# A change to a kernel

A Trainium2 kernel in raw Bass. Each change is traced through the code before it is run; then its result is given, and at the end why.

## The inputs

From the reference program:

~~~python
D_MODEL = 1024
BATCH = 1
SEQ = 1024
DEPTH = 1
GLA_HEADS = 4
GLA_DK = D_MODEL // 16
GLA_DV = D_MODEL // 8
GLA_RANK = 16
GLA_GATE_NORM = 16.0
ML_HEADS = 4
ML_DK = D_MODEL // 16
ML_DV = D_MODEL // 8
ML_CONV = 4
S5_GROUP = 16
S5_WIDTH = D_MODEL // 2
S5_GROUPS = S5_WIDTH // S5_GROUP
S5_STATE = 64
S5_DT_MIN = 0.001
S5_DT_MAX = 0.1
CHUNK = 64
FFN_HIDDEN = ((8 * D_MODEL + 767) // 768) * 256
N_BRANCH = 3
RMS_EPS = 1e-6
IN_SIZES = (
    GLA_HEADS * GLA_DK,
    GLA_HEADS * GLA_DK,
    GLA_HEADS * GLA_DV,
    GLA_RANK,
    GLA_HEADS * GLA_DV,
    ML_HEADS * ML_DK,
    ML_HEADS * ML_DK,
    ML_HEADS * ML_DV,
    ML_HEADS,
    ML_HEADS,
    ML_HEADS * ML_DV,
    S5_WIDTH,
    N_BRANCH * D_MODEL,
)
IN_DIM = sum(IN_SIZES)
DEPTH_2 = 2
MEM_LEN = 256
HEAD_DIM = 64
N_MIX_HEADS = D_MODEL // HEAD_DIM
N_MEM_HEADS = 4
N_TOK_HEADS = N_MIX_HEADS - N_MEM_HEADS
TOK_WIDTH = N_TOK_HEADS * HEAD_DIM
MEM_WIDTH = N_MEM_HEADS * HEAD_DIM
Q_LORA = 384
def setup_inputs(seed=0):
    out = dict(first_inputs(seed))
    for name, value in second_inputs(seed + 1).items():
        if name != "x":
            out[name + "_2"] = value
    return out
def setup_inputs(seed=0):
    import zlib
    import numpy as np
    out = dict(_drawn_inputs(seed))
    spreads = {}
    factors = {'ml_conv_b': 6.677,
     'ml_i_b': 7.322,
     's5_lam_re': 200.0,
     's5_glu_b': 8.0,
     'branch_gate_b': 8.0,
     'mla_q_norm_2': 8.0,
     'mla_kv_norm_2': 8.0,
     'lru_conv_b_2': 20.096,
     'lru_b_rgate_2': 64.0,
     'lru_b_igate_2': 56.961,
     'ln_g_2': 40.268,
     'ln_b_2': 21.52}
    for name, (base, spread) in spreads.items():
        noise = np.random.default_rng([zlib.crc32(name.encode()), seed]).standard_normal(out[name].shape)
        drawn = base * np.exp(spread * noise) if base else spread * noise
        out[name] = jnp.asarray(drawn.astype(out[name].dtype))
    for name, factor in factors.items():
        out[name] = (out[name] * factor).astype(out[name].dtype)
    return out
~~~

## The kernel

This version passes the check below. Parts that the changes do not touch are left out, as marked.

~~~python
import math
from contextlib import ExitStack
import numpy as np
import concourse.bass as bass
from concourse import mybir
F32 = mybir.dt.float32
F32R = mybir.dt.float32r
I32 = mybir.dt.int32
BF16 = mybir.dt.bfloat16
ACT = mybir.ActivationFunctionType
ALU = mybir.AluOpType
AX = mybir.AxisListType
P = 128
D = 1024
T = 1024
DT = D // P
HALF = 512
CH = T // P
RING = 4
# ... lines 20 to 26 left out
HEADS = 4
DK = 64
FFN = 2816
FT = FFN // P
# ... lines 31 to 33 left out
QK = 96
EPS = 1e-6
# ... lines 36 to 41 left out
    at = 0
# ... lines 43 to 54 left out
    at = 0
# ... lines 56 to 62 left out
    def __init__(self, sem, n=0):
        self.sem, self.n = sem, n
    def at(self, k):
        return self.sem, self.n + k
class Link:
    def __init__(self, eng, count):
        self.eng, self.count, self.k, self.i, self.per = eng, count, 0, None, 0
# ... lines 70 to 82 left out
class Part:
    def __init__(self, sp=None, pe=None, act=None, dve=None, pool=None):
        self.sp, self.pe, self.act, self.dve, self.pool = sp, pe, act, dve, pool
        self.left = ()
# ... lines 87 to 90 left out
        first = min(waiting, key=lambda w: w[:2])
        yield first[0]
        at = next(first[2], None)
# ... lines 94 to 102 left out
def build(nc, a):
    ctx = ExitStack()
    with ctx:
        names = {}
        spans = []
        def sb_in(scope, name, shape, dt=F32, high=False):
# ... lines 109 to 128 left out
        def split_in(scope, name, n, cols=T, high=False):
# ... lines 130 to 133 left out
        def sem_again(name):
            return spare.pop(0) if spare else sem(name)
        def over(counts):
            for count, times in counts:
                spare.append(Count(count.sem, count.n + times))
        ps = ctx.enter_context(nc.psum_tensor("ps", [P, 8, HALF], F32))
# ... lines 140 to 145 left out
        mod = sb("mod", [P, 48])
        fold = sb("fold", [P, 32])
        act0 = sb("act0", [P, 8])
        def V(name, j=0, n=1):
            at = VEC[name][0]
            return vec[:, at + j:at + j + n]
# ... lines 152 to 154 left out
        ident, ones = C("ident"), C("ones")
# ... lines 156 to 159 left out
        act_free = sem("act_free")
# ... lines 161 to 204 left out
        def linear(nm, kt, rhs, plan, emit, own=None, ntok=T, split_to=None, aside=None,
                   aside_act=None):
# ... lines 207 to 345 left out
        def token_major(chunks, cols, kt, lhs, dest, aside=None, aside_act=None):
# ... lines 347 to 403 left out
            def on_act(act, link):
                for n in slots:
                    yield 0.2
                    round_slot(act, None, n, 0)
            def on_pool(pool, link):
                for n in slots:
                    yield 1.4
                    rest_of_slot(pool, None, n, 0)
# ... lines 412 to 464 left out
        PAIRS = ((4, 5), (6, 7))
# ... lines 466 to 472 left out
        def dense(at, nm, kt, rhs, plan, emit, banks, pace=1.0, store=None, jobs=None, needs=None, due=None,
# ... lines 474 to 563 left out
            def on_pool(pool, link):
                for sl in range(slots - keep):
                    yield time_of[slot_at[sl]] + 1.4
                    rest_of_slot(pool, None, s0 + sl + RING, slots)
# ... lines 568 to 573 left out
            def on_sp(sp):
# ... lines 575 to 583 left out
        def dense_tokens(at, lhs, dest, banks, pace=1.0, store=None):
            s0, base = stream["slot"], pe_done.n
            step = 3 * MM * pace
            jobs = []
# ... lines 588 to 597 left out
            def on_pe(pe):
# ... lines 599 to 632 left out
            def on_pool(pool, link):
                for sl in range(RING):
                    yield slot_time(sl) + 1.4
                    rest_of_slot(pool, None, s0 + sl + RING, RING)
# ... lines 637 to 643 left out
            def on_sp(sp):
# ... lines 645 to 649 left out
        half_narrow, half_stat, half_root, half_diag, half_spread = (sem("half_narrow"), sem("half_stat"), sem("half_root"),
                                                             sem("half_diagonal"), sem("half_spread"))
        def statistic(at, total, ready, banks, width, dg, st, root=True):
# ... lines 653 to 660 left out
            def on_pe(pe):
# ... lines 662 to 670 left out
                flat = dg.rearrange("p c j -> p (c j)")
# ... lines 672 to 674 left out
            def diagonal():
                nc.vector.tensor_tensor(dg, ident.unsqueeze(1).broadcast_to([P, chunks, P]),
                                        st[:, 1].unsqueeze(2).broadcast_to([P, chunks, P]), ALU.mult
                                        ).then_inc(half_diag.sem, 1)
# ... lines 679 to 691 left out
            def on_act(act, link):
                yield at + 1.8
                act.wait_ge(half_stat.sem, ss)
                nc.scalar.activation(st[:, 1], st[:, 0], ACT.Sqrt).then_inc(half_root.sem, 1)
# ... lines 696 to 698 left out
        tokens = lambda h: slice(h * HALF, (h + 1) * HALF)
        LATE_HALVES = [(u, (0, 1)) for u in range(4)] + [(u, (h,)) for h in range(2) for u in range(4, 8)]
        EARLY_HALVES = [(u, (h,)) for h in range(2) for u in range(4)]
        def split_block(n, src, parts, mul=None, func=None):
# ... lines 703 to 758 left out
        x0 = sb_in(x0_scope, "x0", [P, DT, T], high=True)
        h_scope = ctx.enter_context(ExitStack())
        H = split_in(h_scope, "h", DT)
# ... lines 762 to 770 left out
        def pick_group(g, pick, bank, picked, link):
            nc.vector.tensor_tensor(pick, ps[:, bank, 0:P].rearrange("p (j i) -> p j i", i=32),
                                    own_row[:].unsqueeze(1).broadcast_to([P, 4, 32]), ALU.mult).then_inc(picked[0].sem, 1)
# ... lines 774 to 781 left out
        from_h = moving(H)
# ... lines 783 to 790 left out
        with ExitStack() as scope:
            ada_w = sb_over("ada_w", [P, ADA_RING, 2, HALF], F32, q_at)
            pick = sb_in(scope, "ada_pick", [P, 4, 32])
            sq = sb_in(scope, "norm1_sq", [P, 2, HALF])
            total = sb_in(scope, "norm1_total", [P, T])
            dg = sb_in(scope, "norm1_diag", [P, 2, HALF // P, P])
            st = sb_in(scope, "norm1_stat", [P, 2, 2, HALF // P])
            silu_s, wide_s, picked, fold_s, ada_done = (sem("ada_silu"), sem("ada_wide"), sem("ada_picked"),
                                                        sem("ada_folded"), sem("ada_done"))
            x_s = [sem(f"x0_loaded{i}") for i in range(4)]
            sq_s, acc_s, scaled_s, biased_s, hi_s, lo_dve_s, lo_pool_s = (
# ... lines 802 to 807 left out
            def modulation():
                def on_sp(sp):
# ... lines 810 to 818 left out
                def on_pe(pe):
# ... lines 820 to 827 left out
                def on_act(act, link):
# ... lines 829 to 833 left out
                    nc.scalar.activation(act0[:, 1:2], act0[:, 1:2], ACT.Copy).then_inc(act_free.sem, 8)
# ... lines 835 to 850 left out
            def first_slots():
                def on_sp(sp):
# ... lines 853 to 857 left out
                def on_act(act, link):
                    for n in range(RING):
                        yield split_at(n) - 1.4
                        round_slot(act, None, n, 0)
                def on_pool(pool, link):
                    for n in range(RING + 8):
                        yield split_at(n)
                        rest_of_slot(pool, None, n, 0)
                return Part(on_sp, None, on_act, None, on_pool)
            def squares():
                quarters = [(2 * h + k, h, t) for h in range(2) for k in range(2) for t in range(4 * k, 4 * k + 4)]
                def on_sp(sp):
                    for i in range(4):
                        yield X(i)
                        where = slice(4 * (i % 2), 4 * (i % 2) + 4), tokens(i // 2)
                        sp.dma_start(x0[:, where[0], where[1]], a["x"][:, where[0], where[1]]).then_inc(x_s[i].sem, 16)
                def on_act(act, link):
                    for i, h, t in quarters:
# ... lines 876 to 879 left out
                        if t >= 3:
                            act.wait_ge(acc_s.sem, n - 2)
                        elif h and t:
                            act.wait_ge(acc_s.sem, 7)
                        nc.scalar.activation(sq[:, t % 2] if t else total[:, tokens(h)], x0[:, t, tokens(h)], ACT.Square
                                             ).then_inc(sq_s.sem, 1)
                def on_dve(dve, link):
                    for i, h, t in quarters:
                        if t:
                            yield X(i) + 8.0 + 0.8 * (t % 4)
                            dve.wait_ge(sq_s.sem, 8 * h + t + 1)
                            if t > 1:
                                dve.wait_ge(acc_s.sem, 7 * h + t - 1)
                            nc.vector.tensor_tensor(total[:, tokens(h)], total[:, tokens(h)], sq[:, t % 2], ALU.add
                                                    ).then_inc(acc_s.sem, 1)
                return Part(on_sp, None, on_act, on_dve)
            def normed(h, A, ready, bank):
                cols = tokens(h)
                def on_dve(dve, link):
                    for t in range(10):
                        yield A + 1.2 * t
                        n = 8 * h + t
                        if t < 8:
# ... lines 903 to 908 stand in the diff
                            dve.wait_ge(hi_s.sem, n - 1)
                            if n == 2:
                                dve.wait_ge(kv_t.sem, 8)
                            nc.vector.scalar_tensor_tensor(H[1][:, t - 2, cols], x0[:, t - 2, cols], mod[:, t - 2:t - 1],
                                                           H[0][:, t - 2, cols].bitcast(F32), ALU.add, ALU.subtract
                                                           ).then_inc(lo_dve_s.sem, 1)
                def on_act(act, link):
                    for t in range(8):
                        yield A + 1.2 * t + 0.8
                        n = 8 * h + t
                        act.wait_ge(scaled_s.sem, n + 1)
                        if t % 2 == 0:
                            nc.scalar.activation(H[0][:, t, cols], x0[:, t, cols], ACT.Identity, bias=mod[:, t:t + 1]
                                                 ).then_inc(hi_s.sem, 1)
                        else:
                            nc.scalar.activation(x0[:, t, cols], x0[:, t, cols], ACT.Identity, bias=mod[:, t:t + 1]
                                                 ).then_inc(biased_s.sem, 1)
                            act.wait_ge(biased_s.sem, n // 2 + 1)
                            nc.scalar.activation(H[0][:, t, cols], x0[:, t, cols], ACT.Copy).then_inc(hi_s.sem, 1)
                def on_pool(pool, link):
                    for t in range(1, 8, 2):
# ... lines 930 to 934 left out
                        nc.gpsimd.tensor_tensor(H[1][:, t, cols], x0[:, t, cols], H[0][:, t, cols].bitcast(F32),
                                                ALU.subtract).then_inc(lo_pool_s.sem, 1)
                return Part(None, None, on_act, on_dve, on_pool)
            memT = sb_over("mem_in", [P, DT, MEM], F32, h_lo_at)
            MT = (sb_over("mem_parts_hi", [P, DT, MEM], F32R, h_lo_at + 8 * T),
                  sb_over("mem_parts_lo", [P, DT, MEM], F32R, h_lo_at + 16 * T))
# ... lines 941 to 944 left out
            def memory_keys():
                def on_sp(sp):
# ... lines 947 to 957 left out
                def on_pe(pe):
# ... lines 959 to 1026 left out
            for h in range(2):
                at = X(2 * h + 1) + 12.0
                root = statistic(at, total[:, tokens(h)], [(acc_s.sem, 7 * h + 7)], (2 + h,), D, dg[:, h], st[:, h])
# ... lines 1030 to 1034 left out
            def there(k, h):
                waits = [((lo_pool_s if k % 2 else lo_dve_s).sem, 4 * h + k // 2 + 1)]
# ... lines 1037 to 1043 left out
            heads_in = dense(N0 + 6.0, 5, 8, from_h, ["act", "act", "dve", "dve", "act"], emit, PAIRS,
                             jobs=[(u, (h,)) for h in range(2) for u in range(4)] + [(4, (0, 1))], needs=there,
                             due={0: N0 + 6.0, 1: N0 + 16.0})
# ... lines 1047 to 1053 left out
        def late_modulation(scope, at, pace):
# ... lines 1055 to 1057 left out
            done, picked = sem_again("ada_late_done"), sem_again("ada_late_picked")
            n_late = ADA_SLOTS - ADA_EARLY
            L = lambda n: at + pace * n
            def on_sp(sp):
                for n in range(n_late):
                    yield L(n - 2) + 0.6
                    if n >= 2:
                        sp.wait_ge(*done.at(n - 1))
                    sp.dma_start(slots[:, n % 2].rearrange("p k m -> p (k m)"), a["ada"][ADA_EARLY + n]
                                 ).then_inc(full[n % 2].sem, 16)
            def on_pe(pe):
                for n in range(n_late):
                    yield L(n)
                    if n % 4 == 0 and n >= 8:
                        pe.wait_ge(*picked.at(n // 4 - 1))
                    pe.wait_ge(*full[n % 2].at(16 * (n // 2 + 1)))
                    modulate(n, slots[:, n % 2], n // 4 % 2, done)
            def on_dve(dve, link):
                for g in range(n_late // 4):
                    yield L(4 * g + 3) + 1.2
                    dve.wait_ge(*done.at(4 * g + 4))
                    pick_group(g + ADA_EARLY // 4, pick[:], g % 2, (picked, picked.n + g + 1), link)
                link(nc.vector.tensor_tensor(mod[:, 16:48], mod[:, 16:48], V("ada_b", 16, 32), ALU.add))
                folded(enumerate([("post1_w", 16), ("pre2_w", 32), ("post2_w", 40)], 1), link)
# ... lines 1082 to 1122 left out
        def gate_to_memory(at, b, outbox, banks, pace, keep=0):
            def emit(e, link, m, cols, tile, src):
                return nc.scalar.activation(tile, src, ACT.Sigmoid, bias=V("gate_b", 8 * b + m))
            part = dense(at, 8, 8, from_h, ["act"] * 8, emit, banks, pace, (outbox, lambda m: gates_out[b][:, m]),
                         keep=keep)
            gates_written[b] = part.written
            return part
        def merge_part(at, n, b, parts, scope, outbox, banks, pace=1.0, split_to=None, jobs=None, needs=None):
# ... lines 1131 to 1182 left out
        with ExitStack() as s2:
# ... lines 1184 to 1194 left out
            diag_t, diag_s = sem("gla_diag"), sem("gla_diag_taken")
# ... lines 1196 to 1207 left out
            def scores():
                def on_pe(pe):
# ... lines 1210 to 1381 left out
                                                          sem("gla_spread"), sem("gla_normed"))
# ... lines 1383 to 1505 left out
                    def diagonal(h):
                        if h >= 2:
                            dve.wait_ge(spread_t.sem, h - 1)
                        nc.vector.tensor_tensor(dg[:, h % 2], ident.unsqueeze(1).broadcast_to([P, CH, P]),
                                                st[:, 1, h * CH:(h + 1) * CH].unsqueeze(2).broadcast_to([P, CH, P]),
                                                ALU.mult).then_inc(diag_s.sem, 1)
# ... lines 1512 to 1553 left out
                def on_act(act, link):
                    for m in range(4):
                        yield gate.end * (m + 1) / 4 + 3.5
                        act.wait_ge(gated_s.sem, m + 1)
                        nc.scalar.activation(YP[0][:, m], Y[:, m], ACT.Copy).then_inc(hi_s.sem, 1)
# ... lines 1559 to 1582 left out
                def on_act(act, link):
                    for m, (out, *_) in enumerate(conv_places):
                        yield times[m] + 8.0
                        act.wait_ge(conv_s.sem, m + 1)
                        nc.scalar.activation(out, out, ACT.Silu).then_inc(silu_s.sem, 1)
# ... lines 1588 to 1916 left out
        with ExitStack() as scope:
# ... lines 1918 to 1962 left out
            def activation():
                def on_act(act, link):
                    for t in range(4):
                        yield 0.5 + 3.0 * t
                        nc.scalar.activation(by_block(Y[:, t]), by_step(u_[:, t]), ACT.Gelu_apprx_tanh).then_inc(gelu_s.sem, 1)
                        act.wait_ge(*gelu_s.at(t + 1))
                        nc.scalar.activation(YP[0][:, t], Y[:, t], ACT.Copy).then_inc(hi_s.sem, 1)
# ... lines 1970 to 1972 left out
                def on_dve(dve, link):
                    for t in (0, 2):
                        yield 3.6 + 3.0 * t
                        rest(dve, nc.vector, t, lo_dve)
                def on_pool(pool, link):
                    for t in (1, 3):
                        yield 3.6 + 3.0 * t
                        rest(pool, nc.gpsimd, t, lo_pool)
                return Part(None, None, on_act, on_dve, on_pool)
            def there(k, h):
# ... lines 1983 to 1988 left out
            def gated():
# ... lines 1990 to 1998 left out
                def on_act(act, link):
                    for h in range(2):
                        for u in range(4):
                            yield end(3, h) + 1.0 + 0.7 * u
                            act.wait_ge(*gated_s.at(4 * h + u + 1))
                            nc.scalar.activation(YP[0][:, u, tokens(h)], Y[:, u, tokens(h)], ACT.Copy).then_inc(hi2_s.sem, 1)
# ... lines 2005 to 2010 left out
                def on_pool(pool, link):
                    for h in range(2):
                        yield from rest(pool, nc.gpsimd, h, 1, lo2_pool)
# ... lines 2014 to 2016 left out
            def memory():
                def on_sp(sp):
# ... lines 2019 to 2034 left out
                def on_pe(pe):
# ... lines 2036 to 2169 left out
                def on_pool(pool, link):
# ... lines 2171 to 2182 left out
                def on_dve(dve, link):
# ... lines 2184 to 2225 left out
                    for a_ in range(2):
                        yield 39.5 + 2.2 * a_
                        dve.wait_ge(*added.at(a_ + 1))
# ... lines 2229 to 2240 left out
                    def weights():
                        for n, (t, h) in enumerate(units):
# ... lines 2243 to 2247 left out
                            tt(wt[:, n % 4].rearrange("p (c j) -> p c j", j=P), ps[:, 0].rearrange("p (c j) -> p c j", j=P),
                               C("mask_kq").unsqueeze(1).broadcast_to([P, 4, P]), ALU.subtract).then_inc(arg_s.sem, 1)
# ... lines 2250 to 2254 left out
                    def inverse(t):
# ... lines 2256 to 2261 left out
                        link(nc.vector.reciprocal(t0[:, cols], t0[:, cols]))
# ... lines 2263 to 2270 left out
                    yield from ordered(weights(), inverse(0), inverse(1))
                return Part(on_sp, on_pe, on_act, on_dve, on_pool)
# ... lines 2273 to 2275 left out
            over([(gelu_s, 4), (hi_s, 4), (lo_dve, 2), (lo_pool, 2), (gated_s, 8), (hi2_s, 8), (lo2_dve, 4), (lo2_pool, 4),
                  (row_in, 32), (qk_in, 16), (v_in, 64), (og_in, 16), (units_s, 1), (rows_l, 2), (rows_s, 1), (rows_e, 1),
                  (rows_m, 1), (rows_a, 1), (floor_s, 1), (keys_t, 2), (cols_t, 1), (alpha_t, 2), (cols_s, 1), (alpha_s, 2),
                  (qa_s, 2), (kt_s, 2), (added, 2), (states_s, 2), (max_t, 8), (score_t, 8), (arg_s, 8), (wt_s, 8), (pr_s, 8),
# ... lines 2280 to 2284 left out
        MP = split_in(mp_scope, "merged_parts", DT)
        with ExitStack() as scope:
            hi_s, lo_dve, lo_pool = sem_again("ml_hi"), sem_again("ml_lo_dve"), sem_again("ml_lo_pool")
            def parts_of_y():
                def on_act(act, link):
                    for t in range(4):
                        yield -8.0 + 1.1 * t
                        nc.scalar.activation(YP[0][:, t], Y[:, t], ACT.Copy).then_inc(hi_s.sem, 1)
                def rest(eng, vec_eng, first, count):
                    for t in (first, first + 2):
# ... lines 2295 to 2300 left out
            def parts_there(k, h):
                return [hi_s.at(k + 1), (lo_dve, lo_pool)[k % 2].at(k // 2 + 1)]
            side_by_side(parts_of_y(), merge_part(0.0, 2, 1, YP, scope, None, PAIRS, 1.0, MP, None, parts_there))
            over([(hi_s, 4), (lo_dve, 2), (lo_pool, 2)])
        y_scope.close()
        H = MP
        from_h = moving(H)
        hid_out = nc.dram_tensor("ffn_hidden_out", (P, FT, T), F32, kind="Internal").ap()
        hbox_scope = ctx.enter_context(ExitStack())
        hbox = sb_in(hbox_scope, "ffn_hidden_box", [P, 2, T])
# ... lines 2311 to 2419 stand in the diff
                            nc.scalar.activation(H[0][:, t, cols], tmp[:, n % 4], ACT.Identity,
                                                 bias=mod[:, 24 + t:25 + t]).then_inc(hi_s.sem, 1)
                        else:
                            nc.scalar.activation(tmp[:, n % 4], tmp[:, n % 4], ACT.Identity,
                                                 bias=mod[:, 24 + t:25 + t]).then_inc(biased_s.sem, 1)
# ... lines 2425 to 2452 stand in the diff
                yield hidden.end
# ... lines 2454 to 2460 stand in the diff
            S = sb_in(scope, "ffn_weight_sums", [P, 4, 4 * P])
            copies = sb_in(scope, "ffn_products", [P, 3, HALF])
            copies_at = spans[-1][0]
            gate = sb_in(scope, "ffn_gate", [P, T])
            quarter = sb_over("ffn_quarters", [P, 4, HALF], F32, copies_at)
            box_free = lambda tile: (kept_s[tile % 2].sem, kept_s[tile % 2].n + 16 * (tile // 2))
            back_s, diff_s, t_hi, t_lo_dve, t_lo_pool = (sem_again("ffn_back"), sem_again("ffn_differences"),
                                                         sem_again("ffn_t_hi"), sem_again("ffn_t_lo_dve"),
                                                         sem_again("ffn_t_lo_pool"))
            rounded_s, split_s, sums_s, prod_t, copy_s = (sem_again("ffn_w_rounded"), sem_again("ffn_w_split"),
# ... lines 2471 to 2474 left out
            b_act = act_free.n
            def emit(e, link, m, cols, tile, src):
                at = 2 + m // 2
                if e == "act":
                    link.eng.wait_ge(*box_free(at))
                    return nc.scalar.activation(hbox[:, at % 2], src, ACT.Silu)
                link.eng.wait_ge(act_free.sem, b_act + m // 2 + 1)
                return nc.vector.tensor_tensor(hbox[:, at % 2], hbox[:, at % 2], src, ALU.mult)
            first = dense(0.0, 4, 8, from_h, ["act", "dve"] * 2, emit, PAIRS, keep=4)
            first.left = []
            F1 = first.end
# ... lines 2486 to 2492 left out
            ORDER = (("raw", 0, 0), ("raw", 0, 1), ("sum", 0, 0), ("sum", 1, 0), ("sum", 3, 0), ("sum", 2, 0), ("raw", 1, 1))
# ... lines 2494 to 2498 left out
            def hidden_kept(sp):
                for tile in range(FT):
                    yield -1.0 if tile < 2 else first.job_end[(2 * tile - 3, (0, 1))] + 2.0 if tile < 4 else G(tile - 3) + 3.0
                    if 2 <= tile < 4:
                        sp.wait_ge(dve_free.sem, first.freed[2 * tile - 3])
                    if tile >= 4:
                        sp.wait_ge(*made_s.at(2 * (tile - 3)))
                    sp.dma_start(hid_out[:, tile], hbox[:, tile % 2]).then_inc(kept_s[tile % 2].sem, 16)
            def differences():
# ... lines 2508 to 2532 left out
                def on_act(act, link):
                    for t in range(4):
                        yield TA(t) + 5.5
                        act.wait_ge(*diff_s.at(t + 1))
                        for i in (0, 3, 1, 2):
                            nc.scalar.activation(turned[i][0][:, t], quarter[:, SLOT_OF[i]], ACT.Copy).then_inc(t_hi.sem, 1)
                def on_pool(pool, link):
# ... lines 2540 to 2547 left out
            def products():
# ... lines 2549 to 2556 left out
                def on_pe(pe):
                    for g in range(WINO):
                        banks = [4 * (g % 2) + b for b in range(4)]
                        for j in range(7):
                            yield G(g, j)
                            if j == 0:
                                if g == 1:
                                    pe.wait_ge(act_free.sem, first.freed[2])
                                    pe.wait_ge(dve_free.sem, first.freed[3])
# ... lines 2566 to 2577 left out
                def round_weight(act, g, j):
# ... lines 2579 to 2581 left out
                    elif j % 2 == 0 or j == 6:
                        act.wait_ge(pe_done.sem, first.base + first.slot_event[hs_of(j) // 2])
# ... lines 2584 to 2625 left out
                def on_pool(pool, link):
# ... lines 2627 to 2637 left out
                def on_dve(dve, link):
                    tt = nc.vector.tensor_tensor
                    def sums():
# ... lines 2641 to 2683 left out
                def on_sp(sp):
# ... lines 2685 to 2709 left out
        H = tuple(sb_over(f"h2_{part}", [P, DT, T], F32R, hid_at + n * DT * T * 4) for n, part in enumerate(("hi", "lo")))
        from_h = moving(H)
        c = sb_over("latents", [P, 5, T], F32, hid_at + 2 * DT * T * 4)
        with ExitStack() as scope:
            X2 = sb_in(scope, "x2", [P, DT, T])
            hs = tuple(sb_in(scope, f"hid_{part}", [P, RING, HALF], F32R) for part in ("hi", "lo"))
            x1r = sb_in(scope, "x1_ring", [P, 4, HALF])
            sq = sb_in(scope, "ffn_sq", [P, 2, HALF])
            total = sb_in(scope, "ffn_total", [P, T])
            dg = sb_in(scope, "ffn_diag", [P, 2, HALF // P, P])
            st = sb_in(scope, "ffn_stat", [P, 2, 2, HALF // P])
            split_s, hid_s, sq_s, acc_s = (sem_again("hid_hi"), sem_again("hid_split"), sem_again("ffn_squares"),
                                           sem_again("ffn_sums"))
            app_s, res_s, hi_s, lo_dve_s, lo_pool_s = (
# ... lines 2724 to 2732 left out
            ends = [done_at((2 * h + 2) * FT - 1) for h in range(2)]
# ... lines 2734 to 2739 left out
            def passes():
                def on_pe(pe):
# ... lines 2742 to 2788 left out
                def on_dve(dve, link):
                    def low():
                        for j in range(len(steps)):
                            yield max(j - RING + 1, 0) * STEP + 0.9
                            dve.wait_ge(*split_s.at(j + 1))
                            nc.vector.tensor_tensor(hs[1][:, j % RING], source(j), hs[0][:, j % RING].bitcast(F32),
                                                    ALU.subtract).then_inc(hid_s.sem, 1)
# ... lines 2796 to 2809 left out
                def on_pool(pool, link):
                    for j in range(1, len(steps), 2):
                        yield done_at(j) + 1.5
                        rest_of_slot(pool, None, s0 + j // 2 + RING, 2 * FT)
# ... lines 2814 to 2878 left out
                def on_act(act, link):
                    for t in range(8):
                        yield A + 1.7 * t + 2.2
                        act.wait_ge(*res_s.at(8 * h + t + 1))
                        nc.scalar.activation(H[0][:, t, cols], X2[:, t, cols], ACT.Copy).then_inc(hi_s.sem, 1)
# ... lines 2884 to 3363 left out
                def on_pe(pe):
                    yield E3 + 4.0
                    pe.wait_ge(*acc_s.at(3))
                    for h in range(2):
                        mm = nc.tensor.matmul(ps[:, h], ones, total[:, tokens(h)], start=True, stop=True)
                    mm.then_inc(shift_s.sem, 1)
# ... lines 3370 to 3428 left out
                def diagonal(n, of):
                    return nc.vector.tensor_tensor(dg[:, h, n], ident.unsqueeze(1).broadcast_to([P, chunks, P]),
                                                   of.unsqueeze(2).broadcast_to([P, chunks, P]), ALU.mult)
# ... lines 3432 to 3501 left out
                def on_pool(pool, link):
                    for t in range(1, 8, 2):
                        yield A + 1.3 * t + 2.4
                        pool.wait_ge(*hi_s.at(8 * h + t + 1))
                        nc.gpsimd.tensor_tensor(split[1][:, t, cols], x[:, t, cols], split[0][:, t, cols].bitcast(F32),
                                                ALU.subtract).then_inc(lo_pool_s.sem, 1)
# ... lines 3508 to 3527 left out
            def on_act(act, link):
                for n, m in enumerate(tiles):
                    yield -2.5 + 2.0 * n
                    act.wait_ge(*gated_s.at(first + n + 1))
                    nc.scalar.activation(hi[:, m], z[:, m], ACT.Copy).then_inc(hi_s.sem, 1)
# ... lines 3533 to 3644 left out
                    def on_pool(pool, link):
                        for t in tiles:
                            yield at + 18.5 + 3.0 * (t - tiles[0])
                            pool.wait_ge(*hi_s.at(t + 1))
                            nc.gpsimd.tensor_tensor(c_lo[:, t], tmp[t % 2][:], c_hi[:, t].bitcast(F32), ALU.subtract
                                                    ).then_inc(lo_s.sem, 1)
# ... lines 3651 to 3862 left out
                def low(self, pool, step):
                    for n, m in self.tiles(step):
                        pool.wait_ge(*hi_s.at(n + 1))
                        nc.gpsimd.tensor_tensor(H[1][:, m], Z[:, m], H[0][:, m].bitcast(F32), ALU.subtract
                                                ).then_inc(lo_s.sem, 1)
# ... lines 3868 to 3875 left out
        from_h = moving(H)
# ... lines 3877 to 3971 left out
                def on_pool(pool, link):
                    for t in range(6):
                        yield G[t] + 6.0
                        pool.wait_ge(*i_s.at(t + 1))
                        nc.gpsimd.tensor_tensor(ig[:, t % 2], ig[:, t % 2], xc[:, t % 2], ALU.mult).then_inc(in_s.sem, 1)
# ... lines 3977 to 4093 left out
    at, parts = 0, []
# ... lines 4095 to 4142 left out
        at, n = VEC[name]
# ... lines 4144 to 4164 left out
        at, n = CONST[name]
# ... lines 4166 to 4221 left out
~~~

## The check

Each version is built for the chip and then run in the instruction-level simulator with its race detector on. The run must end, and the outputs must be finite and agree with the reference within bounds. A version can fail by a data race, a semaphore race, a deadlock, NaN or inf, wrong values, a read of memory that it has not written, or a refusal by the build. The simulator fills memory that was never written with NaN and refuses most reads of bytes that still belong to an earlier tile.

## Change 1, to the kernel above

~~~diff
--- before.py
+++ after.py
@@ -903,6 +903,7 @@
                             if t == 0:
                                 dve.wait_ge(*ready)
                                 dve.wait_ge(fold_s.sem, 1)
+                                nc.vector.tensor_copy(V("c", 4 * h, 4), st[:, h, 0])
                             nc.vector.scalar_tensor_tensor(x0[:, t, cols], x0[:, t, cols], fold[:, t:t + 1], ps[:, bank],
                                                            ALU.mult, ALU.mult).then_inc(scaled_s.sem, 1)
                         if t >= 2 and t % 2 == 0:
@@ -2311,109 +2312,158 @@
         kept_s = [sem_again(f"ffn_hidden_kept{j}") for j in range(2)]
         with ExitStack() as scope:
             x1, x0 = (sb_in(scope, name, [P, DT, T]) for name in ("mixed", "x0_again"))
-            sq = sb_in(scope, "mix_sq", [P, 2, T])
-            total = sb_in(scope, "mix_total", [P, T])[:]
+            sq = sb_in(scope, "mix_sq", [P, T])
+            total, scaled_total = (sb_in(scope, name, [P, T]) for name in ("mix_total", "mix_scaled_total"))
+            crossed, cross_total = hbox[:, 1], hbox[:, 0]
             dg = sb_in(scope, "mix_diag", [P, 2, HALF // P, P])
-            st = sb_in(scope, "half_stat", [P, 4, 2, HALF // P])
+            st = sb_in(scope, "half_stat", [P, 2, 6, HALF // P])
+            weight2 = sb_in(scope, "mix_weight2", [P, DT])
             tmp = sb_in(scope, "half_scaled", [P, 4, HALF])
-            x0_s, sq_s, acc_s = sem_again("x0_loaded"), sem_again("mix_squares"), sem_again("mix_sums")
-            app_s, res_s, sq2_s, acc2_s = sem_again("mix_scaled"), sem_again("mix_added"), sem_again("mix_squares2"), sem_again("mix_sums2")
+            x0_s, sq_s, acc_s, cross_s = (sem_again("x0_loaded"), sem_again("mix_squares"), sem_again("mix_sums"),
+                                          sem_again("mix_crossed"))
+            narrow_s, stat_s, root_s, diag_s, spread_s = (sem_again("mix_narrow"), sem_again("mix_mean"), sem_again("mix_root"),
+                                                          sem_again("mix_diagonal"), sem_again("mix_spread"))
+            app_s, res_s = sem_again("mix_scaled"), sem_again("mix_added")
             scaled_s, biased_s, hi_s, lo_dve_s, lo_pool_s = (sem_again("ffn_scaled"), sem_again("ffn_biased"), sem_again("ffn_hi"),
                                                              sem_again("ffn_lo_dve"), sem_again("ffn_lo_pool"))
             place = {job: n for n, job in enumerate(LATE_HALVES)}
             def emit(e, link, m, cols, tile, src):
                 hs = (0, 1) if m < 4 else (cols.start // HALF,)
                 n = place[(m, hs)]
-                if n >= 3:
-                    link.eng.wait_ge(*acc_s.at(n - 2))
-                nc.scalar.activation(sq[:, n % 2, cols] if n else total, src, ACT.Square).then_inc(sq_s.sem, 1)
+                if n:
+                    link.eng.wait_ge(*acc_s.at(n))
+                nc.scalar.activation(sq[:, cols], src, ACT.Square).then_inc(sq_s.sem, 1)
                 return nc.scalar.activation(x1[:, m, cols], src, ACT.Copy)
             mixed = dense(0.0, 8, 8, moving(MP), ["act"] * 8, emit, PAIRS, jobs=LATE_HALVES)
+            def cols_of(hs):
+                return slice(hs[0] * HALF, (hs[-1] + 1) * HALF)
             def sums(dve, link):
-                for n, (m, hs) in enumerate(LATE_HALVES[1:], 1):
+                yield 0.0
+                link(nc.vector.tensor_tensor(weight2[:], fold[:, 8:16], fold[:, 8:16], ALU.mult))
+                for n, (m, hs) in enumerate(LATE_HALVES):
                     yield mixed.job_end[(m, hs)] + 0.8
-                    cols = slice(hs[0] * HALF, (hs[-1] + 1) * HALF)
+                    cols = cols_of(hs)
                     dve.wait_ge(*sq_s.at(n + 1))
-                    if n > 1:
-                        dve.wait_ge(*acc_s.at(n - 1))
-                    nc.vector.tensor_tensor(total[:, cols], total[:, cols], sq[:, n % 2, cols], ALU.add
-                                            ).then_inc(acc_s.sem, 1)
+                    if n == 0:
+                        nc.vector.tensor_copy(total[:, cols], sq[:, cols])
+                        nc.vector.tensor_scalar(scaled_total[:, cols], sq[:, cols], weight2[:, m:m + 1], None, ALU.mult
+                                                ).then_inc(acc_s.sem, 1)
+                        dve.wait_ge(*acc_s.at(1))
+                        continue
+                    dve.wait_ge(*acc_s.at(n))
+                    nc.vector.tensor_tensor(total[:, cols], total[:, cols], sq[:, cols], ALU.add)
+                    nc.vector.scalar_tensor_tensor(scaled_total[:, cols], sq[:, cols], weight2[:, m:m + 1],
+                                                   scaled_total[:, cols], ALU.mult, ALU.add).then_inc(acc_s.sem, 1)
+            def crosses(dve, link):
+                for n, (m, hs) in enumerate(LATE_HALVES):
+                    yield max(mixed.job_end[(m, hs)] + 1.6, mixed.job_end[LATE_HALVES[0]] + 16.0 + n)
+                    cols = cols_of(hs)
+                    dve.wait_ge(act_free.sem, mixed.freed_half[(m, hs[-1])])
+                    if n == 0:
+                        dve.wait_ge(*x0_s.at(16))
+                    else:
+                        dve.wait_ge(*cross_s.at(n))
+                    link(nc.vector.tensor_tensor(crossed[:, cols], x1[:, m, cols], x0[:, m, cols], ALU.mult))
+                    if n == 0:
+                        nc.vector.tensor_scalar(cross_total[:, cols], crossed[:, cols], fold[:, 8 + m:9 + m], None, ALU.mult
+                                                ).then_inc(cross_s.sem, 1)
+                    else:
+                        nc.vector.scalar_tensor_tensor(cross_total[:, cols], crossed[:, cols], fold[:, 8 + m:9 + m],
+                                                       cross_total[:, cols], ALU.mult, ALU.add).then_inc(cross_s.sem, 1)
             ends = [mixed.job_end[(7, (h,))] for h in range(2)]
-            parts = [mixed, Part(dve=sums)]
-            H_AT = [ends[0] + 30.5, ends[1] + 33.5]
-            def residual(h, ready):
-                A = ends[h] + 9.0
+            parts = [mixed, Part(dve=sums), Part(dve=crosses)]
+            H_AT = [ends[h] + 11.5 for h in range(2)]
+            def two_roots(h):
+                at, cols = ends[h] + 4.0, tokens(h)
+                narrow, spread = 2 * h, (2 * h, 2 * h + 1)
+                done = place[(7, (h,))] + 1
+                square, cross, scaled, mean, first, second = (st[:, h, j] for j in range(6))
+                flat = dg[:, h].rearrange("p c j -> p (c j)")
+                def on_pe(pe):
+                    yield at
+                    pe.wait_ge(*acc_s.at(done))
+                    pe.wait_ge(*cross_s.at(done))
+                    for j, sums_of in enumerate((total, cross_total, scaled_total)):
+                        for c in range(4):
+                            mm = nc.tensor.matmul(ps[:, narrow, 4 * j + c:4 * j + c + 1],
+                                                  sums_of[:, HALF * h + c * P:HALF * h + (c + 1) * P], ones[:, 0:1],
+                                                  start=True, stop=True)
+                    mm.then_inc(narrow_s.sem, 1)
+                    for j in range(2):
+                        yield at + 4.0 + 2.5 * j
+                        pe.wait_ge(*diag_s.at(2 * h + j + 1))
+                        nc.tensor.matmul(ps[:, spread[j]], ones, flat, start=True, stop=True).then_inc(spread_s.sem, 1)
+                def diagonal(of):
+                    nc.vector.tensor_tensor(dg[:, h], ident.unsqueeze(1).broadcast_to([P, 4, P]),
+                                            of.unsqueeze(2).broadcast_to([P, 4, P]), ALU.mult).then_inc(diag_s.sem, 1)
+                def on_dve(dve, link):
+                    yield at + 1.5
+                    dve.wait_ge(*narrow_s.at(h + 1))
+                    nc.vector.tensor_scalar(square, ps[:, narrow, 0:4], 1.0 / D, EPS, ALU.mult, ALU.add
+                                            ).then_inc(stat_s.sem, 1)
+                    nc.vector.tensor_scalar(cross, ps[:, narrow, 4:8], 2.0 / D, None, ALU.mult)
+                    link(nc.vector.tensor_scalar(scaled, ps[:, narrow, 8:12], 1.0 / D, None, ALU.mult))
+                    yield at + 3.0
+                    dve.wait_ge(*root_s.at(2 * h + 1))
+                    link(nc.vector.reciprocal(first, first))
+                    diagonal(first)
+                    link(nc.vector.tensor_tensor(mean, scaled, first, ALU.mult))
+                    link(nc.vector.tensor_tensor(mean, mean, cross, ALU.add))
+                    link(nc.vector.tensor_tensor(mean, mean, first, ALU.mult))
+                    link(nc.vector.tensor_tensor(mean, mean, V("c", 4 * h, 4), ALU.add))
+                    nc.vector.tensor_scalar(mean, mean, EPS, None, ALU.max).then_inc(stat_s.sem, 1)
+                    yield at + 5.5
+                    dve.wait_ge(*root_s.at(2 * h + 2))
+                    dve.wait_ge(*spread_s.at(2 * h + 1))
+                    link(nc.vector.reciprocal(second, second))
+                    diagonal(second)
+                def on_act(act, link):
+                    for j, (src, dst) in enumerate(((square, first), (mean, second))):
+                        yield at + 1.8 + 2.6 * j
+                        act.wait_ge(*stat_s.at(2 * h + j + 1))
+                        nc.scalar.activation(dst, src, ACT.Sqrt).then_inc(root_s.sem, 1)
+                return Part(None, on_pe, on_act, on_dve)
+            def normed(h):
+                A = H_AT[h]
                 cols = tokens(h)
                 def on_sp(sp):
                     for t in range(8):
-                        yield A + 1.7 * t + 3.0
+                        yield A + 2.2 * t + 3.0
                         sp.wait_ge(*res_s.at(8 * h + t + 1))
                         sp.dma_start(spilled[:, t, cols], x1[:, t, cols]).then_inc(stored.sem, 16)
                 def on_dve(dve, link):
-                    for t in range(10):
-                        yield A + 1.7 * t
+                    for t in range(11):
+                        yield A + 2.2 * t
+                        n = 8 * h + t
                         if t < 8:
                             if t == 0:
-                                dve.wait_ge(*ready)
+                                dve.wait_ge(*spread_s.at(2 * h + 1))
                             nc.vector.scalar_tensor_tensor(x1[:, t, cols], x1[:, t, cols], fold[:, 8 + t:9 + t],
                                                            ps[:, 2 * h], ALU.mult, ALU.mult).then_inc(app_s.sem, 1)
                             if t % 2 == 0:
-                                dve.wait_ge(*app_s.at(8 * h + t + 1))
-                                if t == 0:
-                                    dve.wait_ge(*x0_s.at(16))
-                                if t:
-                                    dve.wait_ge(*res_s.at(8 * h + t))
+                                dve.wait_ge(*app_s.at(n + 1))
+                                if n:
+                                    dve.wait_ge(*res_s.at(n))
                                 nc.vector.tensor_tensor(x1[:, t, cols], x1[:, t, cols], x0[:, t, cols], ALU.add
                                                         ).then_inc(res_s.sem, 1)
-                        if t >= 3:
-                            dve.wait_ge(*sq2_s.at(8 * h + t - 1))
-                            if t > 3:
-                                dve.wait_ge(*acc2_s.at(7 * h + t - 3))
-                            nc.vector.tensor_tensor(total[:, cols], total[:, cols], sq[:, t % 2, cols], ALU.add
-                                                    ).then_inc(acc2_s.sem, 1)
-                def on_pool(pool, link):
-                    for t in range(1, 8, 2):
-                        yield A + 1.7 * t + 0.8
-                        pool.wait_ge(*app_s.at(8 * h + t + 1))
-                        pool.wait_ge(*res_s.at(8 * h + t))
-                        pool.wait_ge(*x0_s.at(16))
-                        nc.gpsimd.tensor_tensor(x1[:, t, cols], x1[:, t, cols], x0[:, t, cols], ALU.add
-                                                ).then_inc(res_s.sem, 1)
-                def on_act(act, link):
-                    for t in range(8):
-                        yield A + 1.7 * t + 1.8
-                        act.wait_ge(*res_s.at(8 * h + t + 1))
-                        if t >= 3:
-                            act.wait_ge(*acc2_s.at(7 * h + t - 2))
-                        nc.scalar.activation(sq[:, t % 2, cols] if t else total[:, cols], x1[:, t, cols], ACT.Square
-                                             ).then_inc(sq2_s.sem, 1)
-                return Part(on_sp, None, on_act, on_dve, on_pool)
-            def normed(h, ready):
-                A = H_AT[h]
-                cols = tokens(h)
-                def on_dve(dve, link):
-                    for t in range(10):
-                        yield A + 1.1 * t
-                        if t < 8:
-                            n = 8 * h + t
-                            if t == 0:
-                                dve.wait_ge(*ready)
+                        if 1 <= t < 9:
+                            n = 8 * h + t - 1
+                            if t == 1:
+                                dve.wait_ge(*spread_s.at(2 * h + 2))
+                            dve.wait_ge(*res_s.at(n + 1))
                             if n >= 4:
-                                if t % 2:
-                                    dve.wait_ge(*lo_pool_s.at((n - 4) // 2 + 1))
-                                else:
-                                    dve.wait_ge(*lo_dve_s.at((n - 4) // 2 + 1))
-                            nc.vector.scalar_tensor_tensor(tmp[:, n % 4], x1[:, t, cols], fold[:, 16 + t:17 + t],
+                                dve.wait_ge(*(lo_pool_s if n % 2 else lo_dve_s).at((n - 4) // 2 + 1))
+                            nc.vector.scalar_tensor_tensor(tmp[:, n % 4], x1[:, t - 1, cols], fold[:, 15 + t:16 + t],
                                                            ps[:, 2 * h + 1], ALU.mult, ALU.mult).then_inc(scaled_s.sem, 1)
-                        if t >= 2 and t % 2 == 0:
-                            n = 8 * h + t - 2
+                        if t >= 3 and t % 2 == 1:
+                            n = 8 * h + t - 3
                             dve.wait_ge(*hi_s.at(n + 1))
-                            nc.vector.scalar_tensor_tensor(H[1][:, t - 2, cols], tmp[:, n % 4], mod[:, 22 + t:23 + t],
-                                                           H[0][:, t - 2, cols].bitcast(F32), ALU.add, ALU.subtract
+                            nc.vector.scalar_tensor_tensor(H[1][:, t - 3, cols], tmp[:, n % 4], mod[:, 21 + t:22 + t],
+                                                           H[0][:, t - 3, cols].bitcast(F32), ALU.add, ALU.subtract
                                                            ).then_inc(lo_dve_s.sem, 1)
                 def on_act(act, link):
                     for t in range(8):
-                        yield A + 1.1 * t + 0.8
+                        yield A + 2.2 * t + 3.8
                         n = 8 * h + t
                         act.wait_ge(*scaled_s.at(n + 1))
                         if t % 2 == 0:
@@ -2425,28 +2475,36 @@
                             act.wait_ge(*biased_s.at(n // 2 + 1))
                             nc.scalar.activation(H[0][:, t, cols], tmp[:, n % 4], ACT.Copy).then_inc(hi_s.sem, 1)
                 def on_pool(pool, link):
-                    for t in range(1, 8, 2):
-                        yield A + 1.1 * t + 2.0
-                        n = 8 * h + t
-                        pool.wait_ge(*hi_s.at(n + 1))
-                        nc.gpsimd.tensor_tensor(H[1][:, t, cols], tmp[:, n % 4], H[0][:, t, cols].bitcast(F32),
-                                                ALU.subtract).then_inc(lo_pool_s.sem, 1)
-                return Part(None, None, on_act, on_dve, on_pool)
-            acc_at = [sum(1 for m, hs in LATE_HALVES[1:] if place[(m, hs)] <= place[(7, (h,))]) for h in range(2)]
+                    def added():
+                        for t in range(1, 8, 2):
+                            yield A + 2.2 * t + 0.8
+                            n = 8 * h + t
+                            pool.wait_ge(*app_s.at(n + 1))
+                            pool.wait_ge(*res_s.at(n))
+                            nc.gpsimd.tensor_tensor(x1[:, t, cols], x1[:, t, cols], x0[:, t, cols], ALU.add
+                                                    ).then_inc(res_s.sem, 1)
+                    def low():
+                        for t in range(1, 8, 2):
+                            yield A + 2.2 * t + 5.4
+                            n = 8 * h + t
+                            pool.wait_ge(*hi_s.at(n + 1))
+                            nc.gpsimd.tensor_tensor(H[1][:, t, cols], tmp[:, n % 4], H[0][:, t, cols].bitcast(F32),
+                                                    ALU.subtract).then_inc(lo_pool_s.sem, 1)
+                    return ordered(added(), low())
+                return Part(on_sp, None, on_act, on_dve, on_pool)
             for h in range(2):
-                first = statistic(ends[h] + 2.0, total[:, tokens(h)], [acc_s.at(acc_at[h])], (2 * h,), D, dg[:, h], st[:, 2 * h])
-                second = statistic(ends[h] + (24.0 if h == 0 else 26.0), total[:, tokens(h)], [acc2_s.at(7 * h + 7)],
-                                   (2 * h + 1,), D, dg[:, h], st[:, 2 * h + 1])
-                parts += [first, residual(h, first.done), second, normed(h, second.done)]
+                parts += [two_roots(h), normed(h)]
             def emit(e, link, m, cols, tile, src):
                 if e == "act":
+                    if m == 0 and cols.start == 0:
+                        link.eng.wait_ge(*narrow_s.at(2))
                     return nc.scalar.activation(hbox[:, m // 2, cols], src, ACT.Silu)
                 link.eng.wait_ge(free["act"].sem, hidden.freed_half[(m - 1, cols.start // HALF)])
                 return nc.vector.tensor_tensor(hbox[:, m // 2, cols], hbox[:, m // 2, cols], src, ALU.mult)
             def there(k, h):
                 return [(lo_pool_s if k % 2 else lo_dve_s).at((8 * h + k) // 2 + 1)]
-            hidden = dense(H_AT[0] + 5.5, 4, 8, from_h, ["act", "dve"] * 2, emit, PAIRS, jobs=EARLY_HALVES, needs=there,
-                           due=[A + 5.5 for A in H_AT], keep=1)
+            hidden = dense(ends[1] + 3.4, 4, 8, from_h, ["act", "dve"] * 2, emit, PAIRS, jobs=EARLY_HALVES, needs=there,
+                           due=[ends[1] + 3.4, ends[1] + 26.0], keep=1)
             def begin_x0(sp):
                 yield -1.0
                 sp.dma_start(x0[:], a["x"]).then_inc(x0_s.sem, 16)
@@ -2454,7 +2512,8 @@
                 stored.n += 16 * 16
                 sp.wait_ge(stored.sem, stored.n)
             side_by_side(*parts, hidden, Part(begin_x0))
-            over([(x0_s, 16), (sq_s, 12), (acc_s, 11), (app_s, 16), (res_s, 16), (sq2_s, 16), (acc2_s, 14),
+            over([(x0_s, 16), (sq_s, 12), (acc_s, 12), (cross_s, 12), (narrow_s, 2), (stat_s, 4), (root_s, 4), (diag_s, 4),
+                  (spread_s, 4), (app_s, 16), (res_s, 16),
                   (scaled_s, 16), (biased_s, 8), (hi_s, 16), (lo_dve_s, 8), (lo_pool_s, 8)])
         with ExitStack() as scope:
             turned = [split_in(scope, f"ffn_t{i}", 4, HALF) for i in range(1, 5)]
~~~

### Trace

1. Hunks in order.
 - Norm1 `normed`: at t == 0, one `tensor_copy` of `st[:, h, 0]` into `V("c", 4 * h, 4)`.
 - Mix buffers: `sq` becomes [P, T]; `scaled_total`, `weight2` and `st` [P, 2, 6, 4] appear; `crossed`/`cross_total` are `hbox[:, 1]`/`hbox[:, 0]`; new semaphores arrive.
 - `emit`/`sums`: one square buffer, two running totals. `crosses`: products with x0.
 - `two_roots`: banks 2h and 2h+1 replace four `statistic` calls. `normed` absorbs `residual`; loop of 11.
 - `hidden`: starts at `ends[1] + 3.4`, with one ACT wait on `narrow_s`. `over` gets new counts.

2. Does the saved statistic hold the right number? `ready` stands behind the root, diagonal and spread of the norm1 statistic, whose `st[:, 0]` feeds the Sqrt. With width D this is the mean of x0² plus EPS, [P, 4] per half. The overwritten name is the conditioning vector. The same DVE has waited `fold_s` 1, so the early modulation has consumed it. The late one appears to work from `act0`, but `modulate` is left out. The read in `two_roots` is far later on the same DVE, with many waited increments between.

3. Algebra: x1 = r·w·m + x0, so its mean square is r²·mean(w²m²) + 2r·mean(w·m·x0) + mean(x0²). The code forms `(scaled * first + cross) * first + V("c")`, with 1/D on scaled and 2/D on cross. EPS is already in the saved term. The values match.

4. `sq` with one buffer: job n waits `acc_s.at(n)`. n=0 writes freely; DVE copies and scales it, acc 1. n=1 waits 1, n=11 waits 11. Sums n waits `sq_s` n+1, and the acc increment sits on the second of the two readers of `sq`. Both running totals are reread only after `acc_s.at(n)`. Final count 12; half 0 is complete at place 7, count 8, and half 1 at 12, matching `done`.

5. `crosses`: n=0 waits `act_free` for the x1 copy and x0 at 16; later ones wait `cross_s.at(n)`, which closes reuse of `crossed` and `cross_total`. The first product writes all 1024 columns before any partial job. Each product is linked before its reader. x1 of half 0 is scaled in place only after `spread_s`, behind PE's `cross_s` 8. The first writes into `hbox` follow mixed job 0 on PE, hence after the merge matmuls that read the Y parts.

6. Can `hidden` overwrite `hbox` too early? Its first ACT job (m=0, half 0) waits `narrow_s` 2, which follows `cross_s` 12 and the last narrow matmuls. The m=2 job comes later on ACT, and DVE emissions wait for ACT. Closed for both rows.

7. PSUM in `two_roots(0)`: narrow writes 12 columns of bank 0, each its own start/stop group. The Trainium skill's PSUM page says a first matmul clears bits, not data, so earlier columns survive. DVE reads 0:4, 4:8, 8:12; the third is linked; the diagonal is later, and only then does PE fill bank 0. The second spread uses bank 1; half 1 uses 2 and 3; dense jobs use 4 to 7. `dg` is rewritten after `spread_s.at(2h+1)`. No bank meets two engines.

8. Counts: stat 1,2 then 3,4; root, diag and spread likewise. `square` waits stat 2h+1; `mean` follows linked steps. `res_s` alternates DVE even, Pool odd, each waiting n, including n=8 across halves, so each level has one meaning.

9. `normed` indices: at t=1 row 0 uses `fold[:, 16]`; at t=8 row 7 uses column 23. Low at t=3 is row 0 with `mod[:, 24]`, at t=9 row 6 with column 30. `tmp`: n=4 at t=5 needs low 0, issued at t=3; n=5 at t=6 (A+13.2) needs Pool low 1, at A+7.6, before Pool's add of row 5 at A+11.8. n=8 needs low 4 from half 0. These close.

10. Does the early start of `hidden` tie queues in a circle? PE reaches it at ends1+3.4, narrow(1) at +4.0, spread(1) at +8.0 and +10.5. DVE waits narrow at +5.5, root at +7.0, spread at +9.5. If dense steps per k in three matmuls, k=6 falls before +8.0 on PE. Its low part is on DVE at ends0+11.5+19.8 = ends0+31.3. It must precede ends1+9.5, so ends1−ends0 must exceed 21.8.

11. `MM` and the dense loop are left out. The two due times differ by 22.6, which fits four half jobs back to back; with 22.6 the low of k=6 lies at ends1+8.7, before the spread wait. At 0.216 per matmul the gap would be 20.7 and the order would turn into a cycle. For k=7, Pool waits `hi_s` 8, whose DVE scaling is at ends0+29.1, before the stop in either case. Thus the margin is thin but the printed due times favour the safe order.

12. The rest of that interleaving: narrow(1) stands behind only k=0 on PE, whose low is at ends0+18.1. ACT's sqrt at ends1+5.8 and +8.4 need DVE blocks at +5.5 and +7.0. Half 0: PE narrow at ends0+4 needs acc 8 and cross 8, both after job 7 at +0.8 and +1.6. No other circle.

13. H and space: H half 0 is written from ends0+15 on, after PE's narrow(0), which follows every half 0 matmul reading MP. `sq` gives back 4096 bytes, `scaled_total` takes 4096, `st` adds 64 and `weight2` 32: 96 bytes net. The x0 waits dropped from Pool are carried by `app_s`, since DVE itself waited `x0_s` in `crosses`. The new operands are [P, 4] or [P, T] fp32, with at most one PSUM tensor input.

14. Forecast: a pass is most likely. The riskiest new access is `cross_total` in `hbox`, closed by `link.eng.wait_ge(*narrow_s.at(2))`. The remaining risk is a queue cycle at ends1+9.5, dependent on an unprinted constant.

Verdict before the run: it passes the check (chance of passing: 72 in 100).

### Result

The version passed the check. It also gave the right result on a Trainium2 chip.

## Why change 1 passed

A near version failed with a data race:

~~~text
RaceCondition: Single-core race (core 0)
READ(mix_weight2_sb1_8722) without proper synchronization with prior op WRITE(mix_weight2_sb1_8722) which is DVE instruction #549, but this READ is only synchronized with DVE instructions through #548.
Prior Instruction I-9598 : DVE TensorTensor out=[dt.float32@mix_weight2_sb1_8722_set:[[8, 128], [1, 8]]] in=[dt.float32@fold_sb1_55_set+8:[[32, 128], [1, 8]], dt.float32@fold_sb1_55_set+8:[[32, 128], [1, 8]]] op=AluOpType.mult 
[cut]
~~~

From that version to this one:

~~~diff
--- before.py
+++ after.py
@@ -2340,5 +2340,5 @@
             def sums(dve, link):
                 yield 0.0
-                nc.vector.tensor_tensor(weight2[:], fold[:, 8:16], fold[:, 8:16], ALU.mult)
+                link(nc.vector.tensor_tensor(weight2[:], fold[:, 8:16], fold[:, 8:16], ALU.mult))
                 for n, (m, hs) in enumerate(LATE_HALVES):
                     yield mixed.job_end[(m, hs)] + 0.8
@@ -2504,6 +2504,6 @@
             def there(k, h):
                 return [(lo_pool_s if k % 2 else lo_dve_s).at((8 * h + k) // 2 + 1)]
-            hidden = dense(ends[1] + 0.5, 4, 8, from_h, ["act", "dve"] * 2, emit, PAIRS, jobs=EARLY_HALVES, needs=there,
-                           due=[ends[1] + 0.5, ends[1] + 23.0], keep=1)
+            hidden = dense(ends[1] + 3.4, 4, 8, from_h, ["act", "dve"] * 2, emit, PAIRS, jobs=EARLY_HALVES, needs=there,
+                           due=[ends[1] + 3.4, ends[1] + 26.0], keep=1)
             def begin_x0(sp):
                 yield -1.0
~~~

The easiest place to break is `weight2`. DVE writes it once, and DVE then reads it as the per-partition scalar `weight2[:, m:m + 1]`. The wait in front of the first reader, `sq_s`, counts ACT work and says nothing about the DVE write. The line that closes it is `link(nc.vector.tensor_tensor(weight2[:], fold[:, 8:16], fold[:, 8:16], ALU.mult))`.

The near version has the same multiply without `link`. Its message names the write of `mix_weight2` as DVE #549 and says the read is synchronized only through #548. The reader is cut off; it is likely the n == 0 `tensor_scalar` into `scaled_total`. The body of `link` is left out, but the two runs show that it supplies the missing order. The rule comes from the message, and the Trainium skill's VectorE page agrees that DRAIN does not make a same-engine read-after-write safe. That page also measured that one intervening DVE op removes the stale read, and here a `tensor_copy` stands between. Harm on the chip from the near version is therefore unproven and not run.

The near version also starts `hidden` at `ends[1] + 0.5`. The message does not bear on that difference. The passing run shows that the queue order with 3.4 has no cycle.

The trace in hindsight. The forecast was right. One detail of step 13 is false: not every new operand is [P, 4] or [P, T], since the `weight2` multiply works on [P, 8]. 

The deciding access is missing, though: `weight2` appears only by name in step 1 and as 32 bytes in step 13. Its write and first read were never paired, although step 5 made the same check for `crossed`. Steps 4 to 9 close the other new buffers, banks and counts.

The recount holds: 31.3 − 22.6 = 8.7, before 9.5; 96 matmuls at 0.216 give 20.7, below 21.8. Steps 10 to 12 rest on the left-out dense loop and `MM`; step 3 on left-out `statistic` lines for EPS; step 2 on the left-out `modulate`. The result settles these doubts for this version: no cycle, and values within bounds.

To carry over. When a raw Bass change adds a small DVE-written table that later DVE instructions read as a scalar operand, pair the write with its first read and find a DVE completion wait or an explicit drain between them; a wait on an ACT semaphore does not supply it unless ACT was itself ordered after that write, by its own wait or through another engine.
